# A change to a kernel

A Trainium2 kernel in raw Bass. Each change is traced through the code before it is run; then its result is given, and at the end why.

## The inputs

From the reference program:

~~~python
D_MODEL = 1024
BATCH = 1
SEQ = 512
DEPTH = 2
DEC_BATCH = 8
DEC_SEQ = 4
PAST_LEN = 4096
PAGE_SIZE = 128
N_MIXERS = 2
N_MLA_LAYERS = (DEPTH + 1) // 2
N_SWA_LAYERS = DEPTH // 2
RMS_EPS = 1e-6
ROPE_THETA = 10000.0
Q_BLOCK = 128
MLA_HEADS = 8
Q_LORA = 384
KV_LORA = 256
QK_NOPE = 128
QK_ROPE = 64
V_HEAD = 128
MLA_ROW = KV_LORA + QK_ROPE
MLA_SCALE = 1.0 / math.sqrt(QK_NOPE + QK_ROPE)
SWA_HEADS = 16
SWA_KV_HEADS = 4
SWA_GROUP = SWA_HEADS // SWA_KV_HEADS
SWA_HEAD_DIM = 64
WINDOW = 128
SWA_SCALE = 1.0 / math.sqrt(SWA_HEAD_DIM)
N_GROUPS = 4
EXPERTS_PER_GROUP = 8
N_EXPERTS = N_GROUPS * EXPERTS_PER_GROUP
TOP_K_IN_GROUP = 2
D_FF_EXPERT = 512
MOE_BLOCK = 128
kernel_name = 'hybrid_mla_swa_hmoe_step'
~~~

The reference program's inputs, by name, type and shape:

~~~text
x_prompt: float32 [1, 512, 1024]
x_sample: float32 [8, 4, 1024]
cache_mla: float32 [1, 320, 128, 320]
cache_swa_kv: float32 [1, 8, 128, 2, 4, 64]
page_table: int32 [8, 32]
norm_mix: float32 [2, 1024]
norm_ffn: float32 [2, 1024]
norm_final: float32 [1024]
mla_w_a: float32 [1, 1024, 704]
mla_q_norm: float32 [1, 384]
mla_wq_b: float32 [1, 384, 1536]
mla_kv_norm: float32 [1, 256]
mla_wkv_b: float32 [1, 256, 2048]
mla_wo: float32 [1, 1024, 1024]
swa_wqkv: float32 [1, 1024, 1536]
swa_bqkv: float32 [1, 1536]
swa_sinks: float32 [1, 16]
swa_wo: float32 [1, 1024, 1024]
swa_bo: float32 [1, 1024]
moe_w_group: float32 [2, 1024, 4]
moe_b_group: float32 [2, 4]
moe_w_expert: float32 [2, 1024, 32]
moe_b_expert: float32 [2, 32]
moe_w_gate: float32 [2, 32, 1024, 512]
moe_w_up: float32 [2, 32, 1024, 512]
moe_w_down: float32 [2, 32, 512, 1024]
~~~

## The kernel

This version passes the check below. Parts that the changes do not touch are left out, as marked.

~~~python
from contextlib import ExitStack
import concourse.bass as bass
from concourse import mybir
F32 = mybir.dt.float32
I32 = mybir.dt.int32
U32 = mybir.dt.uint32
ALU = mybir.AluOpType
ACT = mybir.ActivationFunctionType
X = mybir.AxisListType.X
XY = mybir.AxisListType.XY
P = 128
D = 1024
KD = D // P
SEQ, NB, NT = 512, 8, 4
NS = NB * NT
PT = SEQ // P
TILES = PT + 1
TOK = SEQ + NS
QL, CL, DR = 384, 256, 64
ROW = CL + DR
H, DN = 8, 128
# ... lines 22 to 27 stand in the diff
UNITS = H * PT
PIECES, BY_ACT, BY_DVE = 9, 4, 5
AT_STEP = ((0, 1), (2,), (3,), (4,), (5,), (6,), (7,), (8,))
SH, SKV, SD = 16, 4, 64
SG = SH // SKV
SUNITS = SH // 2
WIN = 128
SWA_SCALE = 1.0 / SD ** 0.5
QKV = (SH + 2 * SKV) * SD
NE, NG, EG = 32, 4, 8
FF = 512
KF = FF // P
BLK = 64
MORE = (TOK + BLK - 1) // BLK - 1
LIST = 2 * TOK // BLK + 1
FAR = 4096.0
EPS = 1e-6
NEG = -1e30
AHEAD = 2
LOOK = 3
FETCHES = NE
EARLY = 2
INTO = (EARLY, FETCHES // 2)
MADE = NE // 2 - EARLY
SAVES = ((TILES + 1) // 2, TILES // 2)
STORES = NE // 2 + 1
DMA = 16
SUMS_SWA = (TILES, TILES + 1)
ROOT_MOE = (0, 7)
ROOT_SWA = (5, 6)
ROOT_END = 12
SLOTS = 3
LOADS = tuple(sum((2 - e) % SLOTS == s for e in range(NE)) for s in range(SLOTS))
LOGITS = ((6, 7), (2, 4))
NORMED = (None, 0, None, TILES)
BACKS = (2, 2, 1)
OUT_MM = (("wo_mm", TILES + 1), ("wlong_mm", 23))
LAST_FIRST = (0, 1, 2, PT, PT - 1)
EVENTS = {
    "pool": "moe_done z_clear bo_added",
    "vector": """x_pad meansq h_ready hTb a_ms rows_ready cT_ready kv_dve qr_ready
        nm_ready o_m_ready wuk_dve qlat_ready nms_ready
        olat_ready oTs_ready wo_added lg_ready gsub_ready esub_ready sel_ready nb_ready
# ... lines 71 to 75 left out
    "tensor": """hT_mm a_mm rowsT_mm q_mm swap_mm s_mm pT_mm o_mm oT_mm wuk_mm qlat_mm
        qk_mm new_mm pv_mm oc_mm oTs_mm wo_mm lg_mm rank_mm pre_mm
        listrow_mm idx_mm gu_mm ht_mm d_mm xt_mm
        qrep_mm pT_s_mm pTn_mm""",
}
LATER = {
    "wlong_ev": ("nm_ready", UNITS),
    "qkr_ready": ("kv_dve", BY_DVE * PAIRS),
    "wk_ev": ("qr_ready", PAIRS),
    "wscore_ev": ("pT_m_ready", UNITS),
    "wp_norm": ("o_m_ready", UNITS),
    "kb_dve": ("olat_ready", 1),
    "zpT_dve": ("nms_ready", PARTS + 1),
    "wq_ev": ("q_act", BY_ACT * PAIRS),
    "wexp": ("p_ready", UNITS),
    "wpT_ev": ("oT_act", H),
    "woT_ev": ("kv_act", 0),
    "kb_act": ("wuk_act", 3),
    "zexp": ("p_s_ready", PARTS + 1),
    "wlong_mm": ("s_mm", UNITS),
    "wk_mm": ("q_mm", PIECES * PAIRS),
    "wq_mm": ("swap_mm", 0),
    "wscore_mm": ("pT_mm", UNITS),
    "wpT_mm": ("o_mm", UNITS),
    "wpv_mm": ("oT_mm", 0),
    "kb_mm": ("wuk_mm", 4),
    "z_mm": ("new_mm", 1),
    "sum_mm": ("s_mm", UNITS + 23),
    "page_mm": ("a_mm", TILES),
    "direct_ready": ("a_ms", TILES),
    "first_mm": ("rowsT_mm", TILES),
    "first_act": ("cqT_ready", TILES),
    "first_dve": ("cT_ready", TILES),
    "third_pages0": ("w_a_in", 1),
    "third_pages1": ("w_a_late_in", 1),
    "fourth_pages0": ("consts_in", 1),
    "fourth_pages1": ("mlaconst_in", 10),
}
TRANSFERS = {
    "pool": """gain_in consts_in xn_out0 xn_out1 gathered0 gathered1 scattered0 scattered1 late_pages0 late_pages1
        mlaconst_in swaconst_in""",
    "sync": """x_first_in x_in w_a_in w_a_late_in wqp_in wkp_in pages0 pages1 wkvb_in wo_in rows_out gu0_in gu1_in gu2_in
        d0_in d1_in d2_in wqkv_in wo_w_in y_out0 y_out1 state_out windows_out cacheb_in ptab_in rw_in
        ybuf0 ybuf1 ybuf2""",
}
POOLS = TRANSFERS["pool"].split()
MORE_EVENTS = """more_marks more_idx_mm more_idx_cv more_xt_mm more_xeT more_gu_mm more_silu more_hid more_ht_mm
    more_hidT more_d_mm more_y0 more_y1 more_done"""
MORE_TRANSFERS = "more_weights more_gather0 more_gather1 more_scatter0 more_scatter1"
def slot_of(e):
    return (2 - e) % SLOTS
def cols(start, size):
    return slice(start, start + size) if isinstance(start, int) else bass.ds(start, size)
def rows_of(T):
    return NS if isinstance(T, int) and T == PT else P
class Arena:
    def __init__(self, mem, start, end):
        self.mem, self.at, self.end = mem, start, end
    def take(self, *shape, dt=F32):
        n = 1
        for size in shape:
            n *= size
        v = self.mem[:, self.at:self.at + n]
        self.at += n
        assert self.at <= self.end, (self.at, self.end)
        if dt is not F32:
            v = v.bitcast(dt)
        if len(shape) == 2:
            v = v.rearrange("p (a b) -> p a b", a=shape[0])
        elif len(shape) == 3:
            v = v.rearrange("p (a b c) -> p a b c", a=shape[0], b=shape[1])
        elif len(shape) == 4:
            v = v.rearrange("p (a b c d) -> p a b c d", a=shape[0], b=shape[1], c=shape[2])
        return v
def build(nc, a, o):
    with ExitStack() as ctx:
        WORDS = 53200
        mem = ctx.enter_context(nc.sbuf_tensor("mem", [P, WORDS], F32))
        ps = ctx.enter_context(nc.psum_tensor("ps", [P, 8, 512], F32))
        sig = {}
        for names in (*EVENTS.values(), *TRANSFERS.values()):
# ... lines 157 to 163 left out
        def happened(name, k):
            return k + AHEAD + (LATER[name][1] if name in LATER else 0)
        def landed(name, k):
            base, before = LATER.get(name, (name, 0))
            return (k + before if base in POOLS else k + before + AHEAD) * DMA
# ... lines 169 to 182 left out
        before = keep.take(P)
# ... lines 184 to 221 left out
        wo_m = over.take(KD, D)
# ... lines 223 to 225 left out
        m.at = max(m.at, work)
        oT = m.take(H, TOK)
# ... lines 228 to 234 left out
        causal = m.take(SEQ)
        ams = m.take(8)
        qnS = m.take(H, NS)
# ... lines 238 to 241 left out
        def pair_buffers():
            return m.take(SEQ), [m.take(SEQ) for _ in range(2)], [m.take(SEQ) for _ in range(2)], m.take(PT, 2 * DN)
# ... lines 244 to 251 left out
        p_m = [m.take(SEQ) for _ in range(2)]
# ... lines 253 to 259 left out
        wuk = x[:, 0:2 * H * DN].rearrange("p (k h n) -> p k h n", k=2, h=H)
        wukT = x[:, 2 * H * DN:4 * H * DN].rearrange("p (h k c) -> p h k c", h=H, k=2)
        o_s = [None, s.take(NB, CL)]
# ... lines 263 to 267 left out
        wuv = keysT[1][:, 0:2 * H * DN].rearrange("p (k h n) -> p k h n", k=2, h=H)
# ... lines 269 to 272 left out
        o_s[0] = s.take(NB, CL)
        mg, lg_s = (s.take(4, PARTS) for _ in range(2))
        s.at = rest + 2 * PAGES * ROW + 7 * TOK
        sel32 = s.take(NS)
# ... lines 277 to 279 left out
        m_s, other_s, nm_s, l_s, l2_s, w_s = (s.take(PARTS) for _ in range(6))
        dg = s.take(4, PARTS)
        over = Arena(mem, cq_at, cq_at + 2 * QL + CL + 2 * DR + QL)
        olatT = over.take(2, H, NS)
        pick = olatT.rearrange("p k h t -> p (k h t)").rearrange("p (j r) -> p j r", j=4)
# ... lines 285 to 306 left out
        r.at = moe_end - 96 - P
# ... lines 308 to 320 left out
        for at in te_from:
# ... lines 322 to 363 left out
        w.at = te_from[1]
# ... lines 365 to 373 left out
        def xt(T, n=P, c0=0, c1=D):
            return x[0:n, cols(T * D + c0, c1 - c0)]
# ... lines 376 to 385 left out
        def _(sp):
            start_counts(sp, "sync")
            sp.dma_start(xt(0), a["x_prompt"][0, 0:P, :]).then_inc(sig["x_first_in"], DMA)
            w_a_src = a["mla_w_a"][0].rearrange("(p k) n -> p k n", k=KD)
            sp.dma_start(w_a[:, 0:KD // 2], w_a_src[:, 0:KD // 2]).then_inc(sig["w_a_in"], DMA)
            sp.dma_start(w_a[:, KD // 2:], w_a_src[:, KD // 2:]).then_inc(sig["w_a_late_in"], DMA)
            sp.dma_start(x[:, D:PT * D].rearrange("p (t d) -> p t d", t=PT - 1),
                         a["x_prompt"][0, P:].rearrange("(t p) d -> p t d", p=P)).then_inc(sig["x_in"], DMA)
            sp.wait_ge(sig["x_pad"], happened("x_pad", 1))
            sp.dma_start(xt(PT, NS), a["x_sample"].rearrange("b t d -> (b t) d")).then_inc(sig["x_in"], DMA)
# ... lines 396 to 399 left out
            def rows_out(T):
                sp.wait_ge(sig["rows_ready"], happened("rows_ready", T + 1))
                n = rows_of(T)
                dst = (o["mla_rows_sample"][0].rearrange("b t c -> (b t) c") if n == NS
                       else o["mla_rows_prompt"][0, 0][cols(T * P, P), :])
                sp.dma_start(dst, rowbuf[0:n, :]).then_inc(sig["rows_out"], DMA)
            def load_pages(b):
                mine = [16 * i + j for i in range(2) for j in range(8)]
                at = [page for i in range(2) for page in page_numbers(mybir.EngineType.SP, b, mine[8 * i])]
                for n, j in enumerate(mine):
                    if n % 8 == 0:
                        sp.wait_ge(sig["page_mm"], happened("page_mm", 2 * (b - 2) + n // 8 + 1))
                    if n % 8 == 4:
                        sp.wait_ge(sig["pv_mm"], happened("pv_mm", 2 * (b - 2) + n // 8 + 1))
                    sp.dma_start(pages[b % 2][:, j, :], a["cache_mla"][0][bass.ds(at[n], 1)].rearrange("a p c -> p (a c)")
                                 ).then_inc(sig[f"pages{b % 2}" if n < 8 else f"third_pages{b % 2}"], DMA)
            def load_pair(j):
                sp.wait_ge(sig["q_mm"], happened("q_mm", PIECES * j - 2))
                for hh in range(2):
                    head = (2 * j + hh) * (DN + DR)
                    sp.dma_start(wqp[:, :, hh * DN:(hh + 1) * DN], wq[:, :, head:head + DN]).then_inc(sig["wqp_in"], DMA)
                    sp.dma_start(wqp[:, :, 2 * DN + hh * DR:2 * DN + (hh + 1) * DR], wq[:, :, head + DN:head + DN + DR]
                                 ).then_inc(sig["wqp_in"], DMA)
                sp.wait_ge(sig["q_mm"], happened("q_mm", PIECES * j))
                sp.dma_start(wkp, wkv[:, :, j * 4 * DN:(j + 1) * 4 * DN]).then_inc(sig["wkp_in"], DMA)
            load_pair(0)
            for L in range(2):
                sp.dma_start(gainT_ffn[:, L], a["norm_ffn"][L].rearrange("(p k) -> p k", k=KD)).then_inc(sig["rw_in"], DMA)
                sp.dma_start(rw[L][:, :, 0:NG], a["moe_w_group"][L].rearrange("(p k) n -> p k n", k=KD)
                             ).then_inc(sig["rw_in"], DMA)
                sp.dma_start(rw[L][:, :, NG:], a["moe_w_expert"][L].rearrange("(p k) n -> p k n", k=KD)
                             ).then_inc(sig["rw_in"], DMA)
            with sp.Fori(0, PT) as T:
                rows_out(T)
            rows_out(PT)
            wkv_heads = wkv.rearrange("p k (h c n) -> p k h c n", h=H, c=2)
            for j in range(1, PAIRS):
                if j == PAIRS - 1:
                    sp.wait_ge(sig["a_mm"], happened("a_mm", TILES))
                    sp.wait_ge(sig["sumsq_ready"], happened("sumsq_ready", TILES))
                    for k in range(2):
                        sp.dma_start(wuk[:, k], wkv_heads[:, k, :, 0, :]).then_inc(sig["wkvb_in"], DMA)
                load_pair(j)
# ... lines 443 to 450 stand in the diff
            for k in range(2):
                sp.dma_start(wuv[:, k], wkv_heads[:, k, :, 1, :]).then_inc(sig["wkvb_in"], DMA)
            def experts(L):
                start_more(sp, L, "weights")
                def gate_up(e, s):
                    for n, kind in enumerate(("gate", "up")):
                        sp.dma_start(wgt[s][n], a[f"moe_w_{kind}"][L][bass.ds(e, 1)].rearrange("a (p k) f -> p (a k f)", k=KD)
                                     ).then_inc(sig[f"gu{s}_in"], DMA)
                def down(e, s):
                    sp.dma_start(wgt[s][2], a["moe_w_down"][L][bass.ds(e, 1)].rearrange("a (p k) n -> p (a k n)", k=KF)
                                 ).then_inc(sig[f"d{s}_in"], DMA)
                def next_gate_up(e, s):
                    sp.wait_ge(sig["gu_mm"], happened("gu_mm", NE * L + e - 2))
                    gate_up(e, s)
                def next_down(e, s):
                    sp.wait_ge(sig["d_mm"], happened("d_mm", NE * L + e - 2))
                    down(e, s)
                if L:
                    sp.wait_ge(sig["wlong_mm"], happened("wlong_mm", 3 * PT + 1))
                else:
                    sp.wait_ge(sig["pv_mm"], happened("pv_mm", PARTS))
                    gate_up(1, 1)
                    sp.wait_ge(sig["oc_mm"], happened("oc_mm", 1))
                    down(1, 1)
                    sp.wait_ge(sig["oTs_mm"], happened("oTs_mm", 1))
                gate_up(0, 2)
                down(0, 2)
                if L:
                    sp.wait_ge(sig["state_out"], landed("state_out", 2))
                    sp.wait_ge(sig["wpv_mm"], happened("wpv_mm", PT * SUNITS))
                    gate_up(1, 1)
                    down(1, 1)
                sp.wait_ge(sig[OUT_MM[L][0]], happened(*OUT_MM[L]))
                sp.wait_ge(sig["root_ready"], happened("root_ready", ROOT_MOE[L] + TILES))
                gate_up(2, 0)
                for b in range(2):
# ... lines 487 to 514 left out
                for T in range(TILES):
                    if T >= 3:
                        sp.wait_ge(sig[f"ybuf{T % 3}"], landed(f"ybuf{T % 3}", BACKS[T % 3] * L + 1))
                    n = rows_of(T)
# ... lines 519 to 542 left out
            for T in range(TILES):
                sp.wait_ge(sig["y_ready"], happened("y_ready", T + 1))
                n = rows_of(T)
                dst = o["y_prompt"][0][T * P:(T + 1) * P, :] if T < PT else o["y_sample"].rearrange("b t d -> (b t) d")
                sp.dma_start(dst, h_fin[0:n, T, :]).then_inc(sig[f"y_out{T % 2}"], DMA)
            sp.wait_ge(sig["rows_out"], landed("rows_out", TILES))
# ... lines 549 to 552 left out
        def _(g):
# ... lines 554 to 559 left out
            g.wait_ge(sig["w_a_in"], landed("w_a_in", 1))
            for dst, src in ((qgain, row(a["mla_q_norm"][0])), (kvgain, row(a["mla_kv_norm"][0])),
                             (cos_tok, a["c_cos_tok"]), (sin_tok, a["c_sin_tok"]), (causal[:, SEQ - P:], a["c_causal"]), (swap, a["c_swap"]), (cosT, a["c_cosT"]), (sinT, a["c_sinT"])):
# ... lines 563 to 576 left out
            g.dma_start(sel32, a["c_sel32"]).then_inc(sig["mlaconst_in"], DMA)
            for b in range(2, NB):
                mine = [16 * i + 8 + j for i in range(2) for j in range(8)]
                at = [page for i in range(2) for page in page_numbers(mybir.EngineType.Pool, b, mine[8 * i])]
                for n, j in enumerate(mine):
                    if n % 8 == 0:
                        g.wait_ge(sig["page_mm"], happened("page_mm", 2 * (b - 2) + n // 8 + 1))
                    if n % 8 == 4:
                        g.wait_ge(sig["pv_mm"], happened("pv_mm", 2 * (b - 2) + n // 8 + 1))
                    g.dma_start(pages[b % 2][:, j, :], a["cache_mla"][0][bass.ds(at[n], 1)].rearrange("a p c -> p (a c)")
                                ).then_inc(sig[f"late_pages{b % 2}" if n < 8 else f"fourth_pages{b % 2}"], DMA)
            def experts(L):
# ... lines 589 to 600 left out
                if L == 0:
                    g.wait_ge(sig["pT_s_mm"], happened("pT_s_mm", PARTS))
                g.dma_start(gain, row(a["norm_ffn"][L])).then_inc(sig["gain_in"], DMA)
                for n_, T in enumerate(LAST_FIRST):
                    g.wait_ge(sig["h_ready"], happened("h_ready", NORMED[2 * L + 1] + n_ + 1))
                    n = rows_of(T)
# ... lines 607 to 680 left out
            for T in range(TILES):
                n = rows_of(T)
# ... lines 683 to 690 left out
        def _(act):
# ... lines 692 to 701 left out
            def square(L, T):
                act.wait_ge(sig["wo_added"], happened("wo_added", TILES * L + LAST_FIRST.index(T) + 1))
# ... lines 704 to 712 left out
            def turned(L, n_):
                n = rows_of(LAST_FIRST[n_])
# ... lines 715 to 724 left out
            def late_half(T):
                n = rows_of(T)
# ... lines 727 to 732 left out
            def squares(T):
                act.wait_ge(sig["x_in"] if T else sig["x_first_in"], landed("x_in", 2) if T else landed("x_first_in", 1))
                act.activation(v_m[0].rearrange("p t n -> p (t n)"), xt(T), ACT.Square, accum_out=sumsq[:, T:T + 1])
                act.drain().then_inc(sig["sumsq_ready"], 1)
            def latent(T):
                n = rows_of(T)
                A = 2 + 4 * (T % 2)
# ... lines 740 to 751 left out
            def latent_T(T):
                n = rows_of(T)
# ... lines 754 to 769 left out
            def piece(j, n):
# ... lines 771 to 773 left out
                if n == 0:
                    act.wait_ge(sig["qr_ready"], happened("qr_ready", j))
                    copy(qraw[:, 0:SEQ], ps[:, 6, :]).then_inc(sig["q_act"], 1)
# ... lines 777 to 794 left out
            def head_out(hh):
                act.wait_ge(sig["o_mm"], happened("o_mm", PT * (hh + 1)))
                copy(oT[:, hh, 0:SEQ], ps[:, 4 + hh % 2, :]).then_inc(sig["oT_act"], 1)
            def sample_queries(q):
# ... lines 799 to 802 left out
                if q == 2:
                    act.wait_ge(sig["qlat_mm"], happened("qlat_mm", 1))
                    copy(qlat[:, 1].rearrange("p b (h t) -> p b h t", h=H),
                         ps[:, 7, 0:H * NS].rearrange("p (h b t) -> p b h t", h=H, b=NB))
# ... lines 807 to 829 left out
            head_out(H - 1)
# ... lines 831 to 850 left out
            def weights_T(u):
                act.wait_ge(sig["pv_mm"], happened("pv_mm", max(u - 1, 0)))
# ... lines 853 to 861 left out
            def values(u):
                act.wait_ge(sig["pv_mm"], happened("pv_mm", u + 1))
                copy(o_s[u % 2][:, u // 2, :], ps[:, 7, 0:CL]).then_inc(sig["o_s_ready"], 1)
            weigh(0)
            for u in range(PARTS):
                weights_T(u)
                if u + 1 < PARTS:
                    weigh(u + 1)
                else:
                    act.wait_ge(sig["nms_ready"], happened("nms_ready", PARTS + 1))
# ... lines 872 to 945 left out
            def hidden(T):
                n = rows_of(T)
# ... lines 948 to 1043 left out
        def _(v):
# ... lines 1045 to 1047 left out
            v.memset(causal[:, 0:SEQ - P], 0.0)
# ... lines 1049 to 1058 left out
            def early_half(T):
                n = rows_of(T)
# ... lines 1061 to 1066 left out
            def latent(T):
                n = rows_of(T)
                A = 2 + 4 * (T % 2)
# ... lines 1070 to 1088 left out
                v.wait_ge(sig["rows_out"], landed("rows_out", T))
# ... lines 1090 to 1094 left out
                k1, k2 = ps[ch, A + 1, CL:CL + DR // 2], ps[ch, A + 1, CL + DR // 2:ROW]
                for dst, k, t in ((0, k1, c), (1, k2, s_), (2, k2, c), (3, k1, s_)):
# ... lines 1097 to 1101 left out
            def latent_T(T):
                n = rows_of(T)
# ... lines 1104 to 1126 left out
            def piece(j, n):
# ... lines 1128 to 1130 left out
                if n == 1:
                    v.tensor_copy(qnS[:, 2 * j:2 * j + 2, :], ps[:, 7, 0:2 * NS].rearrange("p (h t) -> p h t", h=2))
                    v.tensor_copy(qraw[:, SEQ:], ps[:, 7, 2 * NS:3 * NS])
                    v.drain().then_inc(sig["kv_dve"], 1)
                if n == 2:
                    v.tensor_tensor(qsw[:, 0:SEQ], ps[:, 6, :], sinT[:, 0:SEQ], ALU.mult)
                    v.tensor_tensor(qsw[:, SEQ:], ps[:, 7, P:P + NS], sinT[:, SEQ:], ALU.mult)
# ... lines 1138 to 1140 left out
                    v.tensor_tensor(qr[j % 2], qraw[:, 0:SEQ], qsw[:, 0:SEQ], ALU.add)
                    v.tensor_tensor(qrS[:, j, :], qraw[:, SEQ:], qsw[:, SEQ:], ALU.add)
# ... lines 1143 to 1149 left out
            def largest_m(u):
# ... lines 1151 to 1153 left out
                v.tensor_tensor_reduce(out=p_m[u % 2][:, 0:nk], in0=ps[:, u % 2, 0:nk], in1=causal[:, SEQ - nk:],
# ... lines 1155 to 1186 left out
            def sample_queries(q):
# ... lines 1188 to 1198 left out
                if q == 2:
                    v.wait_ge(sig["qlat_mm"], happened("qlat_mm", 1))
                    v.tensor_copy(qlat[:, 0].rearrange("p b (h t) -> p b h t", h=H),
                                  ps[:, 6, 0:H * NS].rearrange("p (h b t) -> p b h t", h=H, b=NB))
# ... lines 1203 to 1250 left out
            for u in range(PARTS):
                largest(u)
                if u + 2 < PARTS:
# ... lines 1254 to 1262 left out
            v.tensor_reduce(mt[0:NS], mg[0:NS].rearrange(by_half, c=2), XY, ALU.max)
            v.drain()
            over_groups = [mt[0:NS].unsqueeze(2).broadcast_to([NS, NB, 2]), lt_s[0:NS].unsqueeze(2).broadcast_to([NS, NB, 2])]
            for G in range(4):
                v.tensor_tensor(dg[0:NS, G].rearrange("p (b c) -> p b c", c=2), mg[0:NS, G].rearrange("p (b c) -> p b c", c=2),
                                over_groups[0], ALU.subtract)
            v.drain().then_inc(sig["nms_ready"], 1)
            v.wait_ge(sig["p_s_ready"], happened("p_s_ready", PARTS + 1))
            v.tensor_tensor(l_s, l_s, l2_s, ALU.add)
            v.drain()
            for G in range(4):
                v.tensor_scalar(lg_s[0:NS, G], l_s[G * NS:(G + 1) * NS, :], 0.5, None, ALU.mult)
            v.drain()
            late = lg_s[0:NS, 0].rearrange("p (b c) -> p b c", c=2)[:, :, 1]
            v.tensor_tensor(late, late, ln_s[0:NS], ALU.add)
            v.drain()
            v.tensor_tensor(lg_s[0:NS], lg_s[0:NS], dg[0:NS], ALU.mult)
            v.drain()
            v.tensor_reduce(lt_s[0:NS], lg_s[0:NS].rearrange(by_half, c=2), XY, ALU.add)
            v.drain()
            v.reciprocal(lt_s[0:NS], lt_s[0:NS])
            v.drain()
            for G in range(4):
                v.tensor_tensor(w_s[G * NS:(G + 1) * NS, :].rearrange("p (b c) -> p b c", c=2), dg[0:NS, G].rearrange("p (b c) -> p b c", c=2),
                                over_groups[1], ALU.mult)
            v.drain()
            v.wait_ge(sig["o_s_ready"], happened("o_s_ready", PARTS))
            by_half = w_s.rearrange("p (b c) -> p b c", c=2)
            for c in range(2):
                v.tensor_tensor(o_s[c], o_s[c], by_half[:, :, c:c + 1].broadcast_to([P, NB, CL]), ALU.mult)
            v.drain()
            v.tensor_tensor(o_s[0], o_s[0], o_s[1], ALU.add)
            v.drain().then_inc(sig["qlat_ready"], 1)
            def add_out(n_):
                T = LAST_FIRST[n_]
                n = rows_of(T)
                if n_ == 0:
# ... lines 1300 to 1309 stand in the diff
                        v.wait_ge(sig["wo_mm"], happened("wo_mm", n_ + 1 + c))
                    v.tensor_tensor(xt(T, n, c * FF, (c + 1) * FF), xt(T, n, c * FF, (c + 1) * FF), out[c], ALU.add)
                v.drain().then_inc(sig["wo_added"], 1)
            def turned(L, n_):
                n = rows_of(LAST_FIRST[n_])
                if L and n_ == 0:
                    v.wait_ge(sig["state_out"], landed("state_out", 2))
                    v.wait_ge(sig["windows_out"], landed("windows_out", 1 + 2 * NB))
                v.wait_ge(sig["hT_mm"], happened("hT_mm", TILES * (2 * L + 1) + n_ + 1))
                v.wait_ge(sig["lg_mm"], happened("lg_mm", TILES * L + n_ - 1))
                v.tensor_copy(hT_r[L][n_ % 2][:, 4:8, 0:n],
                              ps[:, 1, :].rearrange("p (k t) -> p k t", k=4)[:, :, 0:n]).then_inc(sig["hTb"], 1)
            def inverse(L, T):
                n_ = ROOT_MOE[L] + LAST_FIRST.index(T)
                v.wait_ge(sig["root_ready"], happened("root_ready", n_ + 1))
                v.reciprocal(rstd[:, T:T + 1], rstd[:, T:T + 1])
                v.drain()
            def logits(L, n_):
                T = LAST_FIRST[n_]
                n = rows_of(T)
                if n_ == 0:
                    for b in range(2):
                        v.wait_ge(sig[f"scattered{b}"], landed(f"scattered{b}", STORES * L + 1))
                v.wait_ge(sig["lg_mm"], happened("lg_mm", TILES * L + n_ + 1))
                v.scalar_tensor_tensor(out=lg[L][0:n, T, :], in0=ps[0:n, LOGITS[L][n_ % 2], 0:NG + NE],
                                       scalar=rstd[0:n, T:T + 1], in1=rbias[L][0:n], op0=ALU.mult, op1=ALU.add
                                       ).then_inc(sig["lg_ready"], 1)
            def normed(L, T):
                n = rows_of(T)
                v.scalar_tensor_tensor(out=h_r[L][T][0:n, :], in0=xt(T, n), scalar=rstd[0:n, T:T + 1], in1=gain[0:n, :],
                                       op0=ALU.mult, op1=ALU.mult).then_inc(sig["h_ready"], 1)
            add_out(0)
# ... lines 1342 to 1352 stand in the diff
            v.memset(lg[0], 0.0)
            v.wait_ge(sig["gain_in"], landed("gain_in", 2))
            for T in range(3):
                inverse(0, T)
                normed(0, T)
            add_out(3)
            logits(0, 0)
            turned(0, 1)
            inverse(0, PT)
            normed(0, PT)
            logits(0, 1)
            turned(0, 2)
            logits(0, 2)
            turned(0, 3)
            add_out(4)
            logits(0, 3)
            turned(0, 4)
            inverse(0, PT - 1)
            logits(0, 4)
            v.drain()
            def over_tiles(ap, n):
                return ap[:, 0:n].unsqueeze(1).broadcast_to([P, TILES, n])
            def over_last(ap, n):
                return ap.unsqueeze(2).broadcast_to([P, TILES, n])
            def first_largest(vals, n, top, low, hit, out):
                v.tensor_reduce(top, vals, X, ALU.max)
                v.drain()
                v.tensor_tensor(hit, vals, over_last(top, n), ALU.is_equal)
                v.drain()
                v.tensor_tensor(hit, hit, over_tiles(idxm, n), ALU.mult)
                v.drain()
                v.tensor_reduce(low, hit, X, ALU.min)
                v.drain()
                v.tensor_tensor(out, over_tiles(idxm, n), over_last(low, n), ALU.is_equal)
                v.drain()
            def experts(L):
                f = 2 * L + 1
# ... lines 1390 to 1571 left out
            def combine(L, T):
                n = rows_of(T)
# ... lines 1574 to 1580 left out
            def strip_in(T, c):
# ... lines 1582 to 1585 left out
                for dst, b0, c0, c1 in at:
                    v.scalar_tensor_tensor(out=dst, in0=ps[:, 6 + n % 2, c0:c1], scalar=rstd[:, T:T + 1],
                                           in1=bqkv[:, b0:b0 + c1 - c0], op0=ALU.mult, op1=ALU.add)
                v.drain().then_inc(sig["wlong_ev"], 1)
            def samples_in():
                v.wait_ge(sig["wlong_mm"], happened("wlong_mm", 3 * PT + 1))
                for c, dst, b0, c0, c1 in ((0, qkv[0:NS, 0:FF], 0, 0, FF), (1, qkv[0:NS, FF:2 * FF], FF, 0, FF),
                                           (2, qkv[0:NS, 2 * FF:QK], 2 * FF, 0, QK - 2 * FF), (2, vb[0:NS, PT, :], QK, QK - 2 * FF, FF)):
                    v.scalar_tensor_tensor(out=dst, in0=ps[c * NS:(c + 1) * NS, 6, c0:c1], scalar=rstd4[c * NS:(c + 1) * NS, :],
                                           in1=bqkv[c * NS:(c + 1) * NS, b0:b0 + c1 - c0], op0=ALU.mult, op1=ALU.add)
                v.drain().then_inc(sig["wlong_ev"], 1)
            def turn(T, out):
                n = rows_of(T)
# ... lines 1599 to 1616 left out
            def keys(T):
                n = rows_of(T)
# ... lines 1619 to 1624 left out
            def hidden(T):
                n = rows_of(T)
# ... lines 1627 to 1652 left out
            def add_out(T, n, c):
# ... lines 1654 to 1657 left out
                if c:
                    v.drain().then_inc(sig["wo_added"], 1)
# ... lines 1660 to 1801 left out
            v.drain().then_inc(sig["wo_added"], 1)
# ... lines 1803 to 1821 left out
            def final(T):
                n = rows_of(T)
# ... lines 1824 to 1842 left out
        def _(pe):
            start_counts(pe, "tensor")
            def mm(out, lhsT, rhs, start, stop):
                return pe.matmul(out, lhsT, rhs, start=start, stop=stop)
# ... lines 1847 to 1849 left out
            def turned_m(T):
                n = rows_of(T)
                pe.wait_ge(sig["x_in"] if T else sig["x_first_in"], landed("x_in", 2) if T else landed("x_first_in", 1))
# ... lines 1853 to 1858 left out
            def latent(T):
                n = rows_of(T)
                A = 2 + 4 * (T % 2)
                pe.wait_ge(sig["rows_ready"], happened("rows_ready", T - 1))
                for k in range(KD):
# ... lines 1864 to 1867 left out
                    if T == 0 and k == 0:
                        pe.wait_ge(sig["w_a_in"], landed("w_a_in", 1))
                    if T == 0 and k == KD // 2:
                        pe.wait_ge(sig["w_a_late_in"], landed("w_a_late_in", 1))
                    for part, c0, c1 in ((0, 0, QL), (1, QL, QL + ROW)):
                        at = part * n if T == PT else 0
                        last = mm(ps[at:at + n, A + part, 0:c1 - c0], hT_m[T % 2][:, k, 0:n], w_a[:, k, c0:c1], k == 0, k == KD - 1)
                last.then_inc(sig["a_mm"], 1)
            def latent_T(T):
                n = rows_of(T)
# ... lines 1878 to 1897 left out
            def piece(j, n):
                bank, par = 6 + n % 2, j % 2
                if n == 0:
                    pe.wait_ge(sig["wqp_in"], landed("wqp_in", 4 * (j + 1)))
                    pe.wait_ge(sig["kv_dve"], happened("kv_dve", BY_DVE * j))
                    for k in range(3):
                        last = mm(ps[:, 6, :], wqp[:, k, 2 * DN:3 * DN], cqT[:, k, 0:SEQ], k == 0, k == 2)
                if n == 1:
                    pe.wait_ge(sig["q_act"], happened("q_act", BY_ACT * j))
                    for part in range(3):
                        for k in range(3):
                            last = mm(ps[:, 7, part * NS:(part + 1) * NS], wqp[:, k, part * DN:(part + 1) * DN],
                                      cqT[:, k, SEQ:], k == 0, k == 2)
                if n == 2:
                    pe.wait_ge(sig["q_act"], happened("q_act", BY_ACT * j + 1))
                    pe.wait_ge(sig["kv_dve"], happened("kv_dve", BY_DVE * j + 1))
                    mm(ps[:, 6, :], swap, qraw[:, 0:SEQ], True, True)
                    last = mm(ps[:, 7, P:P + NS], swap, qraw[:, SEQ:], True, True)
                if n in (3, 4):
                    pe.wait_ge(sig["wkp_in"], landed("wkp_in", j + 1))
                    pe.wait_ge(sig["kv_dve"], happened("kv_dve", BY_DVE * j + 2))
                    for k in range(2):
                        last = mm(ps[:, 10 - n, :], wkp[:, k, 2 * (n - 3) * DN:(2 * (n - 3) + 1) * DN], cT[:, k, 0:SEQ], k == 0, k == 1)
                if n in (5, 6):
# ... lines 1922 to 1925 left out
                    for k in range(3):
                        last = mm(ps[:, 12 - n, :], wqp[:, k, (n - 5) * DN:(n - 4) * DN], cqT[:, k, 0:SEQ], k == 0, k == 2)
# ... lines 1928 to 1939 left out
            def scores_m(u):
                j, hh, qi = u // (2 * PT), u // PT % 2, u % PT
# ... lines 1942 to 1947 left out
                mm(ps[:, u % 2, 0:nk], qn[j % 2][hh][:, qi * P:nk], kn[j % 2][hh][:, 0:nk], True, False)
                mm(ps[:, u % 2, 0:nk], qr[j % 2][:, qi * P:nk], krT[hh][:, 0:nk], False, True).then_inc(sig["s_mm"], 1)
# ... lines 1950 to 1955 left out
            def values_m(u):
                j, hh, qi = u // (2 * PT), u // PT % 2, u % PT
# ... lines 1958 to 1963 left out
                for t in range(qi + 1):
                    last = mm(ps[:, 4 + hh, qi * P:(qi + 1) * P], v_m[j % 2][:, t, hh * DN:(hh + 1) * DN], pT_m[u % 2][:, t, :],
                              t == 0, t == qi)
                last.then_inc(sig["o_mm"], 1)
            def sample_queries(q):
                if q < 2:
                    if q == 0:
                        pe.wait_ge(sig["wkvb_in"], landed("wkvb_in", 2))
                        pe.wait_ge(sig["q_act"], happened("q_act", BY_ACT * PAIRS))
                        pe.wait_ge(sig["kv_dve"], happened("kv_dve", BY_DVE * PAIRS))
                    for n in range(2):
# ... lines 1975 to 1978 left out
                        for i in range(4):
                            hh, k = 4 * q + 2 * n + i // 2, i % 2
                            last = flip(ps[:, 6 + n, i * P:(i + 1) * P], wuk[:, k, hh, :])
                        last.then_inc(sig["wuk_mm"], 1)
                if q == 2:
                    pe.wait_ge(sig["wuk_act"], happened("wuk_act", 2))
                    pe.wait_ge(sig["wuk_dve"], happened("wuk_dve", 2))
                    for k in range(2):
                        for hh in range(H):
                            last = mm(ps[:, 6 + k, hh * NS:(hh + 1) * NS], wukT[:, hh, k, :], qnS[:, hh, :], True, True)
# ... lines 1989 to 2004 left out
                if q == 6:
                    pe.wait_ge(sig["qrep_act"], happened("qrep_act", 2))
                    for g in range(2):
                        for k in range(2):
                            mm(ps[:, 6, g * NS:(g + 1) * NS], qlat[:, k, 4 * g:4 * g + 4, :].rearrange("p b q -> p (b q)"),
                               cT[:, k, SEQ:], k == 0, False)
                        last = mm(ps[:, 6, g * NS:(g + 1) * NS], qmix[0:DR, 4 * g:4 * g + 4, :].rearrange("p b q -> p (b q)"),
                                  krT[0][0:DR, SEQ:], False, True)
# ... lines 2013 to 2029 left out
            def scores(u, j0, j1):
                b = u // 2
                if j0 == 0:
                    pe.wait_ge(sig["p_s_ready"], happened("p_s_ready", max(u - 1, 0)))
                    pe.wait_ge(sig["keysT_ready"], happened("keysT_ready", 2 * u + 2))
                for j in range(j0, j1):
                    for r in range(2):
                        rows = slice(64 * r, 64 * (r + 1))
                        for g in range(2):
                            block_ = keysT[u % 2][rows, g * QUARTER * ROW:(g + 1) * QUARTER * ROW].rearrange("p (n c) -> p n c", n=8)
                            last = mm(ps[64 * g:64 * (g + 1), 2 * (u % 2) + r, 0:2 * P].rearrange("p (n k) -> p n k", n=8),
                                      qpairs[j][rows, b, :], block_[:, :, 32 * j:32 * (j + 1)], j == 0, j == ROW // 32 - 1)
                if j1 == ROW // 32:
                    last.then_inc(sig["qk_mm"], 1)
            def weights_T(u):
                if u == 0:
                    pe.wait_ge(sig["oT_act"], happened("oT_act", H))
                pe.wait_ge(sig["p_s_ready"], happened("p_s_ready", u + 1))
                pe.wait_ge(sig["pT_s_ready"], happened("pT_s_ready", u))
                for n in range(8):
                    last = flip(ps[:, 4 + n // 4, n % 4 * P:(n % 4 + 1) * P], p_s[:, n * P:(n + 1) * P])
                last.then_inc(sig["pT_s_mm"], 1)
                if u % 2:
                    pe.wait_ge(sig["pTn_ready"], happened("pTn_ready", u // 2))
                    flip(ps[0:NS, 6, 0:NS], pn[0:NS, u // 2, :]).then_inc(sig["pTn_mm"], 1)
            def values(u):
                page = pages[u // 2 % 2][:, u % 2 * HALF:(u % 2 + 1) * HALF]
                pe.wait_ge(sig["o_s_ready"], happened("o_s_ready", u))
                pe.wait_ge(sig["pT_s_ready"], happened("pT_s_ready", u + 1))
                for i in range(4):
                    for G in range(4):
                        g, n = G // 2, 2 * i + G % 2
                        last = mm(ps[G * NS:(G + 1) * NS, 7, 0:CL], pT_s[u % 2][:, n, g, :],
                                  page[:, 8 * g + n, 0:CL], i == 0, i == 3 and (G > 0 or u % 2 == 0))
                    if i == 1:
                        last.then_inc(sig["page_mm"], 1)
                if u % 2:
# ... lines 2067 to 2093 stand in the diff
                pe.wait_ge(sig["wo_added"], happened("wo_added", TILES * L + n_ + 1))
                pe.wait_ge(sig["hTa"], happened("hTa", TILES * (2 * L + 1) + n_))
                pe.wait_ge(sig["hTb"], happened("hTb", TILES * (2 * L + 1) + n_))
                for k in range(KD):
                    last = flip(ps[:, k // 4, (k % 4) * P:(k % 4) * P + n], x[0:n, T * D + k:(T + 1) * D:KD])
                last.then_inc(sig["hT_mm"], 1)
            def logits(L, n_):
                n = rows_of(LAST_FIRST[n_])
                pe.wait_ge(sig["hTa"], happened("hTa", TILES * (2 * L + 1) + n_ + 1))
                pe.wait_ge(sig["hTb"], happened("hTb", TILES * (2 * L + 1) + n_ + 1))
                pe.wait_ge(sig["lg_ready"], happened("lg_ready", TILES * L + n_ - 1))
# ... lines 2105 to 2124 stand in the diff
            pe.wait_ge(sig["oTs_ready"], happened("oTs_ready", 1))
            turned(0, 0)
            project_out(3)
            logits(0, 0)
            turned(0, 1)
# ... lines 2130 to 2136 stand in the diff
            logits(0, 3)
            turned(0, 4)
            logits(0, 4)
            def keep_busy(n):
                for _ in range(n):
                    mm(ps[:, 7, :], ident, mem[:, TILES * D:TILES * D + FF], True, True)
            def experts(L):
                f = 2 * L + 1
                start_more(pe, L, "idx_mm xt_mm gu_mm ht_mm d_mm")
                pe.sem_inc(sig["more_d_mm"], 1)
                pe.wait_ge(sig["lg_ready"], happened("lg_ready", TILES * L + PT))
                keep_busy(8)
                pe.wait_ge(sig["sel_ready"], happened("sel_ready", L + 1))
                sel, direct = te_both[L][4], directs[L]
                mm(ps[:, 3, 0:TILES * NE], before, sel, True, False)
                for U in range(PT):
                    mm(ps[:, 3, (U + 1) * NE:TILES * NE], ones,
                       sel[:, U, :].unsqueeze(1).broadcast_to([P, PT - U, NE]), False, U == PT - 1)
                for T in range(TILES):
                    last = mm(ps[0:NE, 4, 0:1], sel[:, T, :], ones[:, 0:1], T == 0, T == TILES - 1)
                last.then_inc(sig["rank_mm"], 1)
                def numbers(q, b):
                    pe.wait_ge(sig["onehot_ready"], happened("onehot_ready", FETCHES * L + q + 1))
                    pe.wait_ge(sig["idx_ready"], happened("idx_ready", FETCHES * L + q))
                    turnstile(pe)
                    for T in range(TILES):
                        last = mm(ps[0:BLK, 4, 2 * b:2 * b + 2], onehot[b][:, T, :],
                                  code[:, :, T, cols(q, 1)].rearrange("p c a -> p (c a)"), T == 0, T == TILES - 1)
                    last.then_inc(sig["idx_mm"], 1)
                def rows_made(k):
                    pe.wait_ge(sig["direct_ready"], happened("direct_ready", MADE * L + k - EARLY + 1))
                    pe.wait_ge(sig["first_act"], happened("first_act", MADE * L + k - EARLY))
                    turnstile(pe)
                    pe.wait_ge(sig["first_dve"], happened("first_dve", MADE * L + k - EARLY))
                    for T in range(TILES):
                        for c in range(2):
                            last = mm(ps[c * BLK:(c + 1) * BLK, 7, :], marks[:, T, :], xt(T, P, c * FF, (c + 1) * FF),
# ... lines 2174 to 2318 left out
            def hidden(T):
# ... lines 2320 to 2325 left out
                n = rows_of(T)
# ... lines 2327 to 2341 left out
            def samples(k0, k1):
                if k0 == 0:
# ... lines 2344 to 2346 left out
                for k in range(k0, k1):
# ... lines 2348 to 2350 left out
                if k1 == KD:
                    last.then_inc(sig["wlong_mm"], 1)
            def keys(T):
                n = rows_of(T)
# ... lines 2355 to 2399 left out
            def out(T, n, c, k0, k1):
                if k0 == 0:
# ... lines 2402 to 2404 left out
                for k in range(k0, k1):
                    last = mm(ps[:, 6 + n % 2, :], oT_w[T % 2][:, k, :], wo_w[:, k, c * FF:(c + 1) * FF], k == 0, k == KD - 1)
                if k1 == KD:
# ... lines 2408 to 2427 left out
            for q in range(PT * SUNITS):
# ... lines 2429 to 2441 left out
                if T == 2:
# ... lines 2443 to 2452 left out
                    if u == 7:
# ... lines 2454 to 2456 left out
                        for b in range(NB):
                            for g in range(SKV):
# ... lines 2459 to 2461 left out
                                last = mm(ps[at, 7, b * NS:(b + 1) * NS], qS[rows, g // 2, b, :], kT_w[rows, g, SEQ:], True, True)
# ... lines 2463 to 2529 left out
_INS = ["x_prompt", "x_sample", "cache_mla", "cache_swa_kv", "page_table", "norm_mix", "norm_ffn", "norm_final",
        "mla_w_a", "mla_q_norm", "mla_wq_b", "mla_kv_norm", "mla_wkv_b", "mla_wo", "swa_wqkv", "swa_bqkv",
        "swa_sinks", "swa_wo", "swa_bo", "moe_w_group", "moe_b_group", "moe_w_expert", "moe_b_expert",
        "moe_w_gate", "moe_w_up", "moe_w_down"]
_OUTS = [("y_prompt", (1, SEQ, D)), ("y_sample", (NB, NT, D)), ("mla_rows_prompt", (1, 1, SEQ, ROW)),
         ("mla_rows_sample", (1, NB, NT, ROW)), ("swa_kv_prompt", (1, 1, WIN, 2, SKV, SD)),
         ("swa_kv_sample", (1, NB, WIN, 2, SKV, SD))]
def shape_constants(np):
# ... lines 2538 to 2540 left out
    pos = np.where(tok < SEQ, tok, 4096 + (tok - SEQ) % NT)
# ... lines 2542 to 2546 left out
        np.eye(P, dtype=f), (r[:, None] < r[None, :]).astype(f), np.ones((P, P), f), col(np.arange(BLK)),
        col(np.arange(NE)), col(np.arange(NE) - 1024), col(BLK * np.arange(1, MORE + 1)), r[:, None].astype(f),
        (tok - FAR).astype(f), (2 * tok - FAR).astype(f), (tok < TOK).astype(f)], axis=1)
    at = np.arange(TOK)
# ... lines 2551 to 2585 left out
~~~

## The check

Each version is built for the chip and then run in the instruction-level simulator with its race detector on. The run must end, and the outputs must be finite and agree with the reference within bounds. A version can fail by a data race, a semaphore race, a deadlock, NaN or inf, wrong values, a read of memory that it has not written, or a refusal by the build. The simulator fills memory that was never written with NaN and refuses most reads of bytes that still belong to an earlier tile.

## Change 1, to the kernel above

~~~diff
--- before.py
+++ after.py
@@ -22,6 +22,8 @@
 PAIRS = H // 2
 PAGES = 32
 HALF, QUARTER = PAGES // 2, PAGES // 4
+WO_FIRST = 5
+OUT_BANK = (0, 4, 2, 4, 2)
 PARTS = 2 * NB
 PHYS = 320
 MLA_SCALE = 1.0 / (DN + DR) ** 0.5
@@ -443,8 +445,11 @@
             sp.wait_ge(sig["ptab_in"], landed("ptab_in", 1))
             for b in range(2, NB):
                 load_pages(b)
+            wo = a["mla_wo"][0].rearrange("(k p) n -> p k n", p=P)
+            sp.wait_ge(sig["pv_mm"], happened("pv_mm", PARTS - 3))
+            sp.dma_start(wo_m[:, 0:WO_FIRST], wo[:, 0:WO_FIRST]).then_inc(sig["wo_in"], DMA)
             sp.wait_ge(sig["pv_mm"], happened("pv_mm", PARTS - 2))
-            sp.dma_start(wo_m, a["mla_wo"][0].rearrange("(k p) n -> p k n", p=P)).then_inc(sig["wo_in"], DMA)
+            sp.dma_start(wo_m[:, WO_FIRST:], wo[:, WO_FIRST:]).then_inc(sig["wo_in"], DMA)
             sp.wait_ge(sig["qk_mm"], happened("qk_mm", PARTS))
             sp.dma_start(x[:, 0:PT * D].rearrange("p (t d) -> p t d", t=PT),
                          a["x_prompt"][0].rearrange("(t p) d -> p t d", p=P)).then_inc(sig["x_in"], DMA)
@@ -1300,10 +1305,10 @@
                     v.wait_ge(sig["x_in"], landed("x_in", 3))
                 if n_ < PT:
                     v.wait_ge(sig["wo_mm"], happened("wo_mm", n_ + 1))
-                out = [ps[0:n, 2 + 2 * (n_ % 2) + c, :] for c in range(2)]
+                out = [ps[0:n, OUT_BANK[n_] + c, :] for c in range(2)]
                 if n == NS:
                     out[1] = keysT[0][0:n, 0:FF]
-                    v.tensor_copy(out[1], ps[n:2 * n, 2 + 2 * (n_ % 2) + 1, :])
+                    v.tensor_copy(out[1], ps[n:2 * n, OUT_BANK[n_] + 1, :])
                     v.drain()
                 for c in range(2):
                     if n_ == PT:
@@ -1342,11 +1347,11 @@
             v.wait_ge(sig["oc_mm"], happened("oc_mm", 1))
             for k in range(2):
                 v.tensor_copy(olatT[:, k].rearrange("p h (b t) -> p b h t", b=NB),
-                              ps[:, 0, k * NB * NS:(k + 1) * NB * NS].rearrange("p (b h t) -> p b h t", b=NB, h=H))
+                              ps[:, 6, k * NB * NS:(k + 1) * NB * NS].rearrange("p (b h t) -> p b h t", b=NB, h=H))
             v.drain().then_inc(sig["olat_ready"], 1)
             add_out(1)
             v.wait_ge(sig["oTs_mm"], happened("oTs_mm", 1))
-            v.tensor_copy(oT[:, :, SEQ:], ps[:, 1, 0:H * NS].rearrange("p (h t) -> p h t", h=H)
+            v.tensor_copy(oT[:, :, SEQ:], ps[:, 6, 0:H * NS].rearrange("p (h t) -> p h t", h=H)
                           ).then_inc(sig["oTs_ready"], 1)
             add_out(2)
             turned(0, 0)
@@ -2067,27 +2072,33 @@
                     pe.wait_ge(sig["pTn_ready"], happened("pTn_ready", u // 2 + 1))
                     last = mm(ps[0:NS, 7, 0:CL], pTn[0:NS, :], rowbuf[0:NS, 0:CL], False, True)
                 last.then_inc(sig["pv_mm"], 1)
+            def project_out(n_, c0=0, c1=2, k0=0, k1=H, whole=True):
+                T = LAST_FIRST[n_]
+                n = rows_of(T)
+                pe.wait_ge(sig["wo_added"], happened("wo_added", n_ - 1))
+                for c, k in ([(c, k) for k in range(H) for c in range(2)] if n == NS else
+                             [(c, k) for c in range(c0, c1) for k in range(k0, k1)]):
+                    at = c * NS if n == NS else 0
+                    last = mm(ps[at:at + n, OUT_BANK[n_] + c, :], oT[:, k, T * P:T * P + n], wo_m[:, k, c * FF:(c + 1) * FF],
+                              k == 0, k == H - 1)
+                if whole:
+                    last.then_inc(sig["wo_mm"], 1)
             scores(0, 0, 8)
             pe.wait_ge(sig["qrep_act"], happened("qrep_act", 3))
             scores(0, 8, ROW // 32)
             for u in range(PARTS):
                 if u + 1 < PARTS:
                     scores(u + 1, 0, ROW // 64)
+                else:
+                    pe.wait_ge(sig["wo_in"], landed("wo_in", 1))
+                    project_out(0, 0, 1, 0, 4, whole=False)
                 weights_T(u)
                 if u + 1 < PARTS:
                     scores(u + 1, ROW // 64, ROW // 32)
+                else:
+                    project_out(0, 0, 1, 4, WO_FIRST, whole=False)
+                    project_out(0, 1, 2, 0, 2, whole=False)
                 values(u)
-            def project_out(n_, c0=0, c1=2, k0=0, k1=H):
-                T = LAST_FIRST[n_]
-                n = rows_of(T)
-                pe.wait_ge(sig["wo_added"], happened("wo_added", n_ - 1))
-                for c, k in ([(c, k) for k in range(H) for c in range(2)] if n == NS else
-                             [(c, k) for c in range(c0, c1) for k in range(k0, k1)]):
-                    at = c * NS if n == NS else 0
-                    last = mm(ps[at:at + n, 2 + 2 * (n_ % 2) + c, :], oT[:, k, T * P:T * P + n], wo_m[:, k, c * FF:(c + 1) * FF],
-                              k == 0, k == H - 1)
-                if k1 == H:
-                    last.then_inc(sig["wo_mm"], 1)
             def turned(L, n_):
                 T = LAST_FIRST[n_]
                 n = rows_of(T)
@@ -2105,20 +2116,22 @@
                 for k in range(KD):
                     last = mm(ps[0:n, LOGITS[L][n_ % 2], 0:NG + NE], hT_r[L][n_ % 2][:, k, 0:n], rw[L][:, k, :], k == 0, k == KD - 1)
                 last.then_inc(sig["lg_mm"], 1)
-            pe.wait_ge(sig["wo_in"], landed("wo_in", 1))
-            project_out(0)
+            pe.wait_ge(sig["wo_in"], landed("wo_in", 2))
+            project_out(0, 0, 1, WO_FIRST, H, whole=False)
+            project_out(0, 1, 2, 2, H)
+            project_out(1, 0, 1, whole=False)
             pe.wait_ge(sig["o_s_ready"], happened("o_s_ready", PARTS))
             pe.wait_ge(sig["qlat_ready"], happened("qlat_ready", 2))
             for b in range(NB):
                 for k in range(2):
-                    last = mm(ps[:, 0, (k * NB + b) * NS:(k * NB + b + 1) * NS], o_s[0][:, b, k * P:(k + 1) * P], sel32, True, True)
+                    last = mm(ps[:, 6, (k * NB + b) * NS:(k * NB + b + 1) * NS], o_s[0][:, b, k * P:(k + 1) * P], sel32, True, True)
             last.then_inc(sig["oc_mm"], 1)
-            project_out(1)
+            project_out(1, 1, 2)
             pe.wait_ge(sig["olat_ready"], happened("olat_ready", 1))
             pe.wait_ge(sig["wkvb_in"], landed("wkvb_in", 4))
             for hh in range(H):
                 for k in range(2):
-                    last = mm(ps[:, 1, hh * NS:(hh + 1) * NS], wuv[:, k, hh, :], olatT[:, k, hh, :],
+                    last = mm(ps[:, 6, hh * NS:(hh + 1) * NS], wuv[:, k, hh, :], olatT[:, k, hh, :],
                               k == 0, k == 1)
             last.then_inc(sig["oTs_mm"], 1)
             project_out(2)
@@ -2130,7 +2143,7 @@
             project_out(4, 0, 1)
             logits(0, 1)
             turned(0, 2)
-            project_out(4, 1, 2, 0, 4)
+            project_out(4, 1, 2, 0, 4, whole=False)
             logits(0, 2)
             turned(0, 3)
             project_out(4, 1, 2, 4)
~~~

### Trace

1. The diff, hunk by hunk.
 - Constants: `WO_FIRST = 5`, `OUT_BANK = (0, 4, 2, 4, 2)`.
 - SP: the one load of `wo_m` becomes two. Rows 0:5 go after `pv_mm` PARTS-3, rows 5:8 after `pv_mm` PARTS-2. Both increment `wo_in`.
 - DVE `add_out`: reads banks `OUT_BANK[n_] + c`.
 - DVE: olat and oTs copies read bank 6 instead of banks 0 and 1.
 - PE: `project_out` moves above the loop, gains `whole`, and writes `OUT_BANK` banks. Pieces of tile 0 run in the last trip of the loop after a wait on `landed("wo_in", 1)`.
 - PE after the loop: waits `landed("wo_in", 2)`, finishes tile 0, starts tile 1, puts oc and oTs in bank 6.
 - PE: `project_out(4, 1, 2, 0, 4, whole=False)`.

2. Bytes of `wo_m`. Its shape is [8, 1024] per partition, 8192 words. The old guard was `pv_mm` 14, the end of `values(13)`, the last reader of `pages[0]` for b=6. `pages[0]` is 32*320 = 10240 words, and its first half is 5120 words. Rows 0:5 of `wo_m` are 5*1024 = 5120 words. The new first guard is `pv_mm` 13, the end of `values(12)`, which reads `pages[0][:, 0:16]`. Does the first piece stay inside that half? It does exactly if `wo_m` begins where `pages[0]` begins. The arena line for `over` is left out, so the placement is not settled by a printed line, but the sizes agree. Rows 5:8 wait for 14 as before.

3. Bank 0 in the last trip, u=15. `scores(14)` wrote banks 0 and 1, `scores(15)` banks 2 and 3. `project_out(0, 0, 1, 0, 4)` writes bank 0 before `weights_T(15)`. Can DVE or ACT still be reading bank 0 for u=14? `weights_T(14)` on the same PE queue had `pe.wait_ge(sig["p_s_ready"], happened("p_s_ready", u + 1))`, which is 15, the same count that a `scores(16)` would have required. The readers of u=14 are behind it. Bank 1 is covered by the same wait.

4. Accumulation in banks 0 and 1. Bank 0 gets k=0..3, then k=4, then after the loop k=5..7; start only at k=0, stop only at k=7. Bank 1 gets k=0,1 and then 2..7. The interleaved work writes banks 4, 5, 6 and 7. No second start clears either bank in between, so the sums survive. The rows used before the second load are k=0..4, all inside `WO_FIRST`.

5. Operand `oT`. Tile 0 reads `oT[:, k, 0:128]`. `weights_T(0)` waited for `oT_act` H, earlier on PE. Ready.

6. Banks 4 and 5 for tile 1. `weights_T(15)` writes them, and `values(15)` waits for `pT_s_ready` 16, after which the copies out are complete. `project_out(1, 0, 1)` comes later. Bank 5 likewise.

7. Bank 6. The last `flip` for pTn is written there at u=15, and `values(15)` waits for `pTn_ready` 8. The oc matmuls write it afterwards; oTs waits for `olat_ready` 1, given after DVE's drained copies; `logits(0, 0)` writes bank 6 after `oTs_ready`. Each use is ordered. oc needs 2*8*32 = 512 columns, one full bank.

8. Banks 0 to 5 in the other tiles. `turned(0, 0)` writes banks 0 and 1 after `wo_added` 1, so `add_out(0)` has read them. `project_out(2)` uses 2 and 3: `weights_T(15)` waited for `p_s_ready` 16. `project_out(3)` uses 4 (rows 0:64) after `wo_added` 2. `project_out(4)` uses 2 and 3 after `wo_added` 3. Closed.

9. Counts of `wo_mm`. Tile 0: one, from `project_out(0, 1, 2, 2, H)`. Tile 1: one, from `(1, 1, 2)`. Tiles 2 and 3: one each. Tile 4: `(4, 0, 1)` and `(4, 1, 2, 4)`, two. The total is 6 = TILES+1, which `OUT_MM` expects, and `add_out(4)` waits 5 and 6. No wait starves.

10. Semaphore `wo_in`. `landed("wo_in", 1)` is (1+2)*16 = 48, `landed("wo_in", 2)` is 64; the start value is 32. Can the value 48 be reached other than by the first load finishing? SP issues load 1 after `pv_mm` 13, then waits only for `pv_mm` 14 and issues load 2. No SP line waits for load 1 to land. PE reaches its wait after `values(14)`, `pv_mm` 15, so nothing on PE holds load 2 back until the wait has passed: `values(13)` already released it. Both loads may be in flight with the same semaphore, each adding 16 in single steps from engines that finish independently.

11. A concrete schedule: load 1 has posted 10 of its increments and load 2 has posted 6. The value is 32+10+6 = 48, PE passes, and `project_out(0, 0, 1, 0, 4)` reads rows of `wo_m` not yet landed. The Trainium skill (DMA: Bandwidth & Descriptors) describes this case: two DMAs in flight on one semaphore let an intermediate wait pass early, and completion is not FIFO even on one issuing queue. The later 64 is sound, being the total of both.

12. Does another event separate the loads? Elsewhere the kernel gives split loads different names, `w_a_in`/`w_a_late_in`, `x_first_in`/`x_in`, `pages`/`third_pages`. The reused `wkvb_in` counts 2 and 4 are kept apart: loads 3 and 4 are issued after SP's page loop, whose `pv_mm` waits lie beyond PE's wait for 2. For `wo_in` no such order exists.

13. Weighing. Banks, flags and `wo_mm` counts close; the placement of `wo_m` is probable. The wait for `wo_in` 48 can be met by a mix of two loads' increments on any schedule, as the ordering is absent from the program. The forecast is a semaphore race at that wait, with a data race on `wo_m` as its consequence.

Verdict before the run: it fails with a semaphore race (chance of passing: 9 in 100).

### Result

The version failed with a semaphore race.

~~~text
SemaphoreRace: PE (I-8294) waits for semaphore $213 wo_in >= 48, which can be met by SP (I-855) (incremented it to 48) and also by SP (I-857) (incremented it to 64): on hardware the wait may pass after either.
~~~

## Trying a fix

Steps 10 and 11 already found this fault: PE (I-8294) waits for $213 `wo_in` >= 48, while SP's loads I-855 and I-857 can both be in flight. The repair must order the second load after the first has landed; an SP wait supplies that without another semaphore.

~~~diff
--- before.py
+++ after.py
@@ -450,4 +450,5 @@
             sp.dma_start(wo_m[:, 0:WO_FIRST], wo[:, 0:WO_FIRST]).then_inc(sig["wo_in"], DMA)
             sp.wait_ge(sig["pv_mm"], happened("pv_mm", PARTS - 2))
+            sp.wait_ge(sig["wo_in"], landed("wo_in", 1))
             sp.dma_start(wo_m[:, WO_FIRST:], wo[:, WO_FIRST:]).then_inc(sig["wo_in"], DMA)
             sp.wait_ge(sig["qk_mm"], happened("qk_mm", PARTS))
~~~

SP now issues the second load only after `wo_in` has reached 48 with the first load alone in flight, so its increments follow those that PE's wait counts. The counts 48 and 64 stay. The first load waits only for `pv_mm` 13, so the new wait closes no cycle. The remaining risk is a data race hidden so far: the five rows must lie in the released half of `pages[0]`, which rests on a left-out arena line. Chance of passing: 84 in 100.

The patched version passed the check.

The run confirms that this order ends the semaphore race and that no other check then fails; the patched version was not run on a chip. The patch cures the fault. It gives up the overlap of the two loads and holds SP's next `x_in` load behind it. A semaphore of its own for the second load, as with `w_a_late_in`, would mend it too, so the try was wrong that the repair must order the second load after the first has landed. The remark on the half of `pages[0]` leans on a left-out line.

## Why change 1 failed

The message names the two increments that decide the case: PE's wait for at least 48 counted the one of I-855 and did not count the one of I-857. An increment that such a wait did not count is safe when it is ordered after the wait or after the counted increments, and here it was ordered after neither. The Trainium skill's "DMA: Bandwidth & Descriptors" gives the mechanism.

A chip would be harmed too: PE could multiply by rows of `wo_m` that have not landed (not run). The original kernel had one load and one wait.

The trace in hindsight. The forecast was right, and steps 10 and 11 decided it.

Step 8 is false in "uses 4 (rows 0:64)". For the sample tile `at = c * NS` goes with `OUT_BANK[n_] + c`, so it writes bank 4 rows 0:32 and bank 5 rows 32:64.

Step 13 is false in "a mix of two loads' increments on any schedule". A mix needs both loads in flight. If the first has landed before the second is issued, 48 is exact.

Step 2 rested on the left-out placement of `wo_m`, and step 3 on left-out readers of the score banks. The patched version keeps both arrangements, so the check accepts them; a chip is not settled by that.

To carry over. When one DMA load is split in two and a consumer starts on the first part, check that the two loads do not share a semaphore unless the second is issued only after the intermediate count has been waited for.
